# A change to a kernel

A Trainium2 kernel in Tile. Each change is traced through the code before it is run; then its result is given, and at the end why.

## The inputs

From the reference program:

~~~python
D_MODEL = 1024
BATCH = 1
SEQ = 512
DEPTH = 2
EXPAND = 2
D_INNER = EXPAND * D_MODEL
CHUNK = 128
NORM_EPS = 1e-6
S5_WIDTH = D_INNER // 2
S5_GROUP = 16
S5_GROUPS = S5_WIDTH // S5_GROUP
S5_STATE = 64
SSD_WIDTH = D_INNER - S5_WIDTH
SSD_HEAD_DIM = 64
SSD_HEADS = SSD_WIDTH // SSD_HEAD_DIM
SSD_GROUPS = 2
SSD_REP = SSD_HEADS // SSD_GROUPS
SSD_STATE = 128
SSD_CONV = 4
SSD_CONV_DIM = SSD_WIDTH + 2 * SSD_GROUPS * SSD_STATE
AB_PROJ = D_INNER + S5_WIDTH + SSD_CONV_DIM + SSD_HEADS
RET_HEADS = 4
RET_QK_DIM = D_MODEL // RET_HEADS
RET_V_DIM = D_INNER // RET_HEADS
RET_PROJ = 2 * RET_HEADS * RET_QK_DIM + 2 * D_INNER
ROPE_BASE = 10000.0
N_EVEN = (DEPTH + 1) // 2
N_ODD = DEPTH // 2
kernel_name = 's5_ssd_retention_hybrid'
F32 = jnp.float32
_first_inputs = setup_inputs
_narrow_inputs = setup_inputs
~~~

The reference program's inputs, by name, type and shape:

~~~text
x: float32 [1, 512, 1024]
layer_norm_w: float32 [2, 1024]
ab_w_in: float32 [1, 1024, 4624]
s5_lam_re: float32 [1, 64, 64]
s5_lam_im: float32 [1, 64, 64]
s5_log_dt: float32 [1, 64]
s5_b_re: float32 [1, 64, 64, 16]
s5_b_im: float32 [1, 64, 64, 16]
s5_c_re: float32 [1, 64, 16, 64]
s5_c_im: float32 [1, 64, 16, 64]
s5_d: float32 [1, 1024]
s5_glu_w: float32 [1, 1024, 1024]
s5_glu_b: float32 [1, 1024]
ssd_conv_w: float32 [1, 4, 1536]
ssd_conv_b: float32 [1, 1536]
ssd_dt_bias: float32 [1, 16]
ssd_a_log: float32 [1, 16]
ssd_d: float32 [1, 16]
ssd_norm_w: float32 [1, 1024]
ab_w_out: float32 [1, 2048, 1024]
ret_w_in: float32 [1, 1024, 6144]
ret_gn_w: float32 [1, 2048]
ret_gn_b: float32 [1, 2048]
ret_w_out: float32 [1, 2048, 1024]
final_norm_w: float32 [1024]
~~~

## The kernel

This version passes the check below. Parts that the changes do not touch are left out, as marked.

~~~python
import math
from contextlib import ExitStack, contextmanager
import numpy as np
import concourse.bass as bass
import concourse.tile as tile
from concourse import mybir
from concourse.masks import make_identity
from concourse._compat import with_exitstack
F32 = mybir.dt.float32
F32R = mybir.dt.float32r
I32 = mybir.dt.int32
AF = mybir.ActivationFunctionType
ALU = mybir.AluOpType
P = 128
SEQ = 512
D = 1024
KD = D // P
EPS = 1e-6
NC4 = SEQ // P
T5 = 8
NK = SEQ // T5
# ... lines 22 to 36 stand in the diff
LN2_LO = -2.12194440e-4
TWO_PI_1 = 6.28125
TWO_PI_2 = 0.0019350051879882812
TWO_PI_3 = 2.0 * math.pi - 6.28125 - 0.0019350051879882812
@with_exitstack
def trunk_kernel(ctx: ExitStack, tc: tile.TileContext, a: dict, out: bass.AP):
    nc = tc.nc
    vec, act, pool, pe, sp = nc.vector, nc.scalar, nc.gpsimd, nc.tensor, nc.sync
    cp = ctx.enter_context(tc.tile_pool(name="cp", bufs=1))
    wq = ctx.enter_context(tc.tile_pool(name="wq", bufs=2))
    hp = ctx.enter_context(tc.tile_pool(name="hp", bufs=1))
    wp = ctx.enter_context(tc.tile_pool(name="wp", bufs=2))
    tp = ctx.enter_context(tc.tile_pool(name="tp", bufs=1))
    sv = ctx.enter_context(tc.tile_pool(name="sv", bufs=1))
    sm = ctx.enter_context(tc.tile_pool(name="sm", bufs=1))
    pp = ctx.enter_context(tc.tile_pool(name="pp", bufs=4, space=bass.MemoryType.PSUM))
    dp = ctx.enter_context(tc.tile_pool(name="dp", bufs=1, space=bass.MemoryType.DRAM))
    def acc(name):
        return pp.tile([P, 512], F32, name=name, tag="acc", bufs=3)
    def aux(name, tag="a"):
        return pp.tile([P, 512], F32, name=name, tag=tag, bufs=2 if tag == "a" else 3)
    def const(name, shape, src=None):
        t = cp.tile(shape, F32, name=name)
        if src is not None:
            sp.dma_start(t, src)
        return t
    wcount = [0]
    wdma = {}
    def after(name):
        return tc.issue_after(wdma[name])
    @contextmanager
    def rank(v):
        old = tc.cur_priority
        tc.cur_priority = v
        yield
        tc.cur_priority = old
    def rank_w():
        wcount[0] += 1
        return rank(-2000000 + 20 * wcount[0])
    def rank_e():
        return rank(-1000000 + 20 * wcount[0])
    def ld_w(src, name, halves=1, ahead=0):
        raw = wp.tile([P, KD, P], F32, name=name + "w", tag="raw", bufs=3)
        with rank(tc.cur_priority - ahead):
# ... lines 81 to 88 stand in the diff
                act.activation(h[:, k:k + n], raw[:, k:k + n], AF.Copy)
                vec.tensor_tensor(lo[:, k:k + n], raw[:, k:k + n], h[:, k:k + n].bitcast(F32), op=ALU.subtract)
        return h, lo
    def mm3(ps, w, xh, xl, ks=range(KD), start=True, stop=True):
        wh, wl = w
        ks = list(ks)
        for i, k in enumerate(ks):
            pe.matmul(ps, wh[:, k, :], xh[k], start=start and i == 0, stop=False)
            pe.matmul(ps, wh[:, k, :], xl[k], start=False, stop=False)
            pe.matmul(ps, wl[:, k, :], xh[k], start=False, stop=stop and i == len(ks) - 1)
    def split(src, th, tl):
        act.activation(th, src, AF.Copy)
        vec.tensor_tensor(tl, src, th.bitcast(F32), op=ALU.subtract)
    lnw = const("lnw", [P, 2, KD])
    ident = cp.tile([P, P], F32, name="ident")
    make_identity(nc, ident)
    ones = cp.tile([P, 1], F32, name="ones")
    vec.memset(ones, 1.0)
    def rsqrt_col(parts, n, name):
        r = sm.tile([P, 8], F32, name=name, tag="rs_col", bufs=2)
        st, ms, ms8, y, t, u = (r[:, i:i + 1] for i in range(6))
        vec.tensor_scalar(st, parts[0], n * EPS, None, op0=ALU.add)
        for p in parts[1:-1]:
            vec.tensor_tensor(st, st, p, op=ALU.add)
        vec.tensor_scalar(ms, st, parts[-1], 1.0 / n, op0=ALU.add, op1=ALU.mult)
        vec.tensor_scalar(y.bitcast(I32), ms.bitcast(I32), 1, None, op0=ALU.logical_shift_right)
        vec.tensor_scalar(ms8, ms, -1.0 / 8192, None, op0=ALU.mult)
        vec.tensor_scalar(y.bitcast(I32), y.bitcast(I32), -1.0, 1597463007.0, op0=ALU.mult, op1=ALU.add)
        vec.scalar_tensor_tensor(t, y, y, ms, op0=ALU.mult, op1=ALU.mult)
        vec.scalar_tensor_tensor(u, t, -3.0, y, op0=ALU.add, op1=ALU.mult)
        vec.scalar_tensor_tensor(t, u, u, ms, op0=ALU.mult, op1=ALU.mult)
        vec.scalar_tensor_tensor(y, t, -12.0, u, op0=ALU.add, op1=ALU.mult)
        vec.scalar_tensor_tensor(t, y, y, ms8, op0=ALU.mult, op1=ALU.mult)
        vec.scalar_tensor_tensor(u, t, 768.0 / 8192, y, op0=ALU.add, op1=ALU.mult)
        return u
    def rsqrt_small(y, ss, n, name, w=4):
        ms = sm.tile([P, w], F32, name=name + "ms", tag="rs_ms", bufs=2, padded_shape=[P, 4])
        vec.tensor_scalar(ms, ss, 1.0 / n, EPS, op0=ALU.mult, op1=ALU.add)
        yi = sm.tile([P, w], I32, name=name + "yi", tag="rs_yi", bufs=2, padded_shape=[P, 4])
        vec.tensor_scalar(yi, ms.bitcast(I32), 1, None, op0=ALU.logical_shift_right)
        vec.tensor_scalar(yi, yi, -1.0, 1597463007.0, op0=ALU.mult, op1=ALU.add)
        cur = yi.bitcast(F32)
        for it in range(3):
            t = sm.tile([P, w], F32, name=f"{name}t{it}", tag="rs_t", bufs=2, padded_shape=[P, 4])
# ... lines 133 to 136 left out
    def rstd(sqs, n, name, bc):
        ps = aux(name + "ps")
        for c in range(NC4):
            for i, s in enumerate(sqs):
                pe.matmul(ps[:, c:c + 1], s[:, c * P:(c + 1) * P], ones,
                          start=i == 0, stop=i == len(sqs) - 1)
        y = sm.tile([P, 4], F32, name=name + "y", tag="rs_y", bufs=4)
        rsqrt_small(y, ps[:, 0:4], n, name)
        pb = aux(name + "pb")
        for c in range(NC4):
            pe.transpose(pb[:, c * P:(c + 1) * P], y[:, c:c + 1].broadcast_to([P, P]), ident)
        act.activation(bc, pb, AF.Copy)
        return y
    def t(tag, name, dt=F32, n=SEQ):
        return (hp if tag in ("x", "m") else tp).tile([P, n], dt, name=name, tag=tag, bufs=BUFS[tag], padded_shape=[P, SEQ + 4 if tag == "p" else SEQ])
    def f(name, shape, dt=F32):
        return tp.tile(shape, dt, name=name, tag="f", bufs=BUFS["f"])
    def big(name, shape):
        return tp.tile(shape, F32, name=name, tag="big", bufs=1)
# ... lines 156 to 169 stand in the diff
            return raw
        def mm1(ps, raw, x):
            for k in range(KD):
                pe.matmul(ps, raw[:, k, :], x[k], start=k == 0, stop=k == KD - 1)
        def proj(src, name, tag="acc", ahead=0):
            ps = acc(name) if tag == "acc" else aux(name, tag)
            if name in SPLIT:
                mm3(ps, ld_w(src, name, ahead=ahead), xh, xl)
            else:
                mm1(ps, ld_raw(src, name, ahead), xn)
            return ps
        warm = aux("warm", "b")
        with rank(-4000000):
            for i in range(WARM):
                pe.matmul(warm[:, 0:P], ones.broadcast_to([P, P]), ones.broadcast_to([P, P]), start=True, stop=True)
            act.activation(sv.tile([P, 1], F32, name="warm_act"), ones, AF.Copy)
        rbc = cp.tile([P, SEQ], F32, name="rbc0")
        with rank(-3000000):
            s5pr = t("m", "s5p", n=192).rearrange("p (i w) -> p i w", w=64)
            sp.dma_start(s5pr, a["s5p"])
            sp.dma_start(lnw, a["lnw"])
            w0 = []
            for k in range(KD):
                sp.dma_start(xs[k], a["xT"][k])
                if k == 0:
                    w0 += [ld_raw(a["w_u"][m], f"u{m}") for m in range(1)]
            w0 += [ld_raw(a["w_u"][m], f"u{m}") for m in range(1, 2)]
            for k in range(KD):
                q = t("p", f"xq{k}")
                act.activation(q, xs[k], AF.Square)
                act.activation(xs[k], xs[k], AF.Identity, scale=lnw[:, 0, k:k + 1])
                if k:
                    vec.tensor_tensor(sq[0], sq[0], q, op=ALU.add)
                sq.append(q)
            pu = [acc(f"u{m}") for m in range(2)]
            for k in range(KD):
                pe.matmul(pu[0], w0[0][:, k, :], xs[k], start=k == 0, stop=k == KD - 1)
            rstd(sq[:1], D, "rs0", rbc)
# ... lines 208 to 227 stand in the diff
                if m > 1:
                    act.activation(ud, sd, AF.Copy)
                else:
# ... lines 231 to 293 stand in the diff
            g = t("v", f"cva{m}")
            with rank_e():
                act.activation(g, ps, AF.Identity, scale=cvw[:, m, 3:4], bias=cvw[:, m, 4:5])
                for j in range(2, -1, -1):
                    d = 3 - j
                    vec.scalar_tensor_tensor(g[:, d:], ps[:, 0:SEQ - d], cvw[:, m, j:j + 1], g[:, d:],
# ... lines 300 to 312 stand in the diff
                pe.matmul(ps_cb[:, gr * P:(gr + 1) * P], bT[gr][:, cs], cT[gr][:, cs], start=True, stop=True)
            cbn = t("s", f"cbn{c}").rearrange("p (i g l) -> p i g l", i=2, g=2)
            cbm, bn = cbn[:, 0], cbn[:, 1]
            vec.tensor_tensor(cbm, ps_cb[:, 0:256].rearrange("p (g l) -> p g l", g=2),
                              tri.unsqueeze(1).broadcast_to([P, 2, P]), op=ALU.mult)
            if c < NC4 - 1:
                ps_b = aux(f"pb{c}", "b")
                for gr in range(2):
                    pe.transpose(ps_b[:, gr * P:(gr + 1) * P], bT[gr][:, cs], ident)
                act.activation(bn.rearrange("p g l -> p (g l)"), ps_b[:, 0:256], AF.Copy)
            for gr in range(2):
                hs = slice(8 * gr, 8 * gr + 8)
                xdt = t("v", f"xdt{c}{gr}").rearrange("p (h d) -> p h d", d=64)
                ps_x = aux(f"px{c}{gr}", "b")
                for i in range(4):
# ... lines 328 to 357 stand in the diff
                                             ps_y[:, pr * P:(pr + 1) * P], op0=ALU.mult, op1=ALU.add)
                if c == 0:
                    prev[gr] = t("s", f"prev{gr}")
                    act.activation(prev[gr], ps_s, AF.Copy)
                elif c < NC4 - 1:
                    h_ = prev[gr].rearrange("p (h d) -> p h d", d=64)
                    vec.tensor_tensor(h_, h_, cd[:, c, hs].unsqueeze(2).broadcast_to([P, 8, 64]), op=ALU.mult)
                    vec.tensor_tensor(prev[gr], prev[gr], ps_s, op=ALU.add)
        z_d = dp.tile([16, P, SEQ], F32, name="z_d")
        def gate_in(m):
            ps = proj(a["w_za" if m >= 8 else "w_zb"][m % 8], f"z{m}", ahead=AZ)
            with rank_e():
                zt = t("p", f"z{m}s")
                act.activation(zt, ps, AF.Silu if m in SILU_Z else AF.Copy)
                sp.dma_start(z_d[m], zt)
        y5h, y5l, za = [None] * 8, [None] * 8, [None] * 8
        ybh, ybl = [None] * 8, [None] * 8
        def glu_in(m):
            if za[m - m % 2] is None:
                zp = f(f"za{m}r", [P, 2, SEQ])
                za[m - m % 2:m - m % 2 + 2] = [zp[:, 0], zp[:, 1]]
            zt = za[m]
            sp.dma_start(zt, z_d[8 + m])
# ... lines 381 to 387 stand in the diff
            if m // 2 in GELU_P:
                act.activation(y, y, AF.Gelu_apprx_tanh)
            (pool if m in POOL_Z else vec).tensor_tensor(zt, zt, y, op=ALU.mult)
            split(y, h, lo)
            y5h[m], y5l[m] = h, lo
        def ssd_norm(gr):
            yb = xbc[0:8]
            sqs = []
            for i in range(4):
                m = 4 * gr + i
                zt = t("p", f"zb{m}r")
                sp.dma_start(zt, z_d[m])
                if m not in SILU_Z:
                    act.activation(zt, zt, AF.Silu)
                pool.tensor_tensor(yb[m], yb[m], zt, op=ALU.mult)
                act.activation(zt, yb[m], AF.Square)
                if i:
                    pool.tensor_tensor(sqs[0], sqs[0], zt, op=ALU.add)
                sqs.append(zt)
            rg = t("m", f"rg{gr}")
            rstd(sqs[:1], 512, f"rsg{gr}", rg)
            for i in range(4):
                m = 4 * gr + i
                vec.scalar_tensor_tensor(yb[m], yb[m], chp[:, 1, m:m + 1], rg, op0=ALU.mult, op1=ALU.mult)
# ... lines 412 to 422 stand in the diff
            mm3(ps, ld_w(a["w_glu"][m], f"gl{m}"), y5h, y5l)
            with rank_e():
                sg = t("p", f"sg{m}")
                act.activation(sg, ps, AF.Sigmoid, bias=chp[:, 3, m:m + 1])
                vec.tensor_tensor(sg, sg, za[m], op=ALU.mult)
                h, lo = t("x", f"yah{m}", F32R), t("x", f"yal{m}", F32R)
# ... lines 429 to 449 stand in the diff
        eng.tensor_tensor(t1, xr, yr, op=ALU.mult)
        eng.tensor_tensor(t2, xi, yi, op=ALU.mult)
        eng.tensor_tensor(orr, t1, t2, op=ALU.subtract)
        eng.tensor_tensor(t1, xr, yi, op=ALU.mult)
        eng.tensor_tensor(t2, xi, yr, op=ALU.mult)
        eng.tensor_tensor(oi, t1, t2, op=ALU.add)
    def s5_params(pr):
        W = 64
        cnt = [0]
        scr = [t("m", f"s5scr{i}").rearrange("p (i w) -> p i w", w=W) for i in range(3)]
        scr2 = t("m", "s5scr3").rearrange("p (i w) -> p i w", w=2 * W)
        def s():
# ... lines 462 to 480 left out
        sf, em = exp_parts(pr[:, 2, :])
        dt = s()
        vec.tensor_tensor(dt, em, sf, op=ALU.add)
        lr = s()
        vec.tensor_scalar(lr, pr[:, 0, :], -1e-4, None, op0=ALU.min)
        li = pr[:, 1, :]
        xa = s()
        vec.tensor_tensor(xa, lr, dt, op=ALU.mult)
        sf, em = exp_parts(xa)
        mag = s()
        vec.tensor_tensor(mag, em, sf, op=ALU.add)
# ... lines 492 to 494 left out
        vec.tensor_tensor(th, li, dt, op=ALU.mult)
        n = s()
        vec.tensor_scalar(n, th, 0.5 / math.pi, MAGIC, op0=ALU.mult, op1=ALU.add)
        vec.tensor_scalar(n, n, MAGIC, None, op0=ALU.subtract)
        for cst in (TWO_PI_1, TWO_PI_2, TWO_PI_3):
            vec.scalar_tensor_tensor(th, n, -cst, th, op0=ALU.mult, op1=ALU.add)
        hh = scr2[:, 0]
        vec.tensor_scalar(hh[:, 0:W], th, 0.5, None, op0=ALU.mult)
        vec.scalar_tensor_tensor(n, hh[:, 0:W], -1.0, hh[:, 0:W], op0=ALU.mult, op1=ALU.max)
        vec.tensor_scalar(hh[:, W:], n, -1.0, 0.5 * math.pi, op0=ALU.mult, op1=ALU.add)
        zz = scr2[:, 1]
        vec.tensor_tensor(zz, hh, hh, op=ALU.mult)
# ... lines 507 to 511 left out
        vec.scalar_tensor_tensor(qq, qq, 1.0, hh, op0=ALU.add, op1=ALU.mult)
# ... lines 513 to 519 left out
        vec.tensor_tensor(nr, cm_, mag, op=ALU.mult)
        vec.tensor_tensor(nr, nr, em1, op=ALU.add)
        vec.tensor_scalar(pw[:, 0, 0, :], nr, 1.0, None, op0=ALU.add)
        den, t1, t2 = s(), s(), s()
        vec.tensor_tensor(den, lr, lr, op=ALU.mult)
        vec.tensor_tensor(t1, li, li, op=ALU.mult)
        vec.tensor_tensor(den, den, t1, op=ALU.add)
        vec.reciprocal(den, den)
# ... lines 528 to 530 left out
        vec.tensor_tensor(t1, nr, lr, op=ALU.mult)
        vec.tensor_tensor(t2, ai, li, op=ALU.mult)
        vec.tensor_tensor(t1, t1, t2, op=ALU.subtract)
        vec.tensor_tensor(cf[:, 0, :], t1, den, op=ALU.mult)
        vec.tensor_tensor(t1, ai, lr, op=ALU.mult)
        vec.tensor_tensor(t2, nr, li, op=ALU.mult)
        vec.tensor_tensor(t1, t1, t2, op=ALU.add)
# ... lines 538 to 540 left out
        for n_ in (1, 2, 4):
            base = pw[:, n_ - 1, :, :]
            sh_ = [P, n_, W]
            cmul(vec, (pw[:, n_:2 * n_, 0, :], pw[:, n_:2 * n_, 1, :]),
                 (pw[:, 0:n_, 0, :], pw[:, 0:n_, 1, :]),
                 (base[:, 0, :].unsqueeze(1).broadcast_to(sh_), base[:, 1, :].unsqueeze(1).broadcast_to(sh_)),
                 sh_, "pw", (cm1[:, 0:n_, :], cm2[:, 0:n_, :]))
        al = f("s5al", [P, 8, 2, 32])
        sb = [P, 8, 32]
        cmul(vec, (al[:, :, 0, :], al[:, :, 1, :]),
             (pw[:, :, 0, 32:64], pw[:, :, 1, 32:64]),
             (cf[:, 0, 32:64].unsqueeze(1).broadcast_to(sb), cf[:, 1, 32:64].unsqueeze(1).broadcast_to(sb)),
             sb, "al", (cm1[:, :, 0:32], cm2[:, :, 0:32]))
        pws = sv.tile([P, 2, 8, 2, 32], F32, name="s5pws")
        pool.memset(pws[:, :, 0, 0, :], 1.0)
        pool.memset(pws[:, :, 0, 1, :], 0.0)
        for par in range(2):
            q = slice(64 * par, 64 * par + 64)
            act.activation(pws[0:64, par, 1:8], pw[q, 0:7, :, 0:32], AF.Copy)
            for c in range(2):
                act.activation(pws[64:128, par, 1:8, c], pw[q, 0:7, c, 0:32], AF.Copy, scale=1.0 - 2.0 * c)
        al_d = dp.tile([8, 2, 64, 2, 32], F32, name="al_d")
        for h in range(2):
            sp.dma_start(al_d[:, :, :, h].rearrange("k c x f -> x (k c) f"),
                         al[64 * h:64 * h + 64].rearrange("p k c f -> p (k c) f"))
        m8 = sv.tile([P, 32], F32, name="s5m8")
        vec.tensor_tensor(m8, mag[:, 0:32], mag[:, 0:32], op=ALU.mult)
        for _ in range(2):
            vec.tensor_tensor(m8, m8, m8, op=ALU.mult)
        rot = big("rot", [P, 2, 32, NK])
# ... lines 571 to 588 left out
        for _ in range(3):
# ... lines 590 to 593 left out
        while n < NK:
# ... lines 595 to 597 left out
            for k0 in range(0, n, 16):
                nn = min(16, n - k0)
                sh = [P, 32, nn]
                cc, cs_ = (lv[:, i].unsqueeze(2).broadcast_to(sh) for i in range(2))
                xr, xi = (rot[:, i, :, k0:k0 + nn] for i in range(2))
# ... lines 603 to 608 left out
    def s5_setup(s5):
        kd = dp.tile([4, P, 2, 256], F32, name="kd")
        zt = f("s5z", [P, 2, P])
        pool.memset(zt, 0.0)
        for j in range(4):
            sp.dma_start(kd[j, :, :, 0:P], zt)
        cf = s5["cf"]
        sH = [P, 16, 16]
        bAh, bd = [], []
        for ci in range(2):
            x = t("m", f"s5bA{ci}").rearrange("p (g c) -> p g c", c=16)
            sp.dma_start(x, a["s5bA"][:, ci])
            bAh.append(x)
        cm = t("m", "s5cm").rearrange("p (i g c) -> p i g c", i=2, c=16)
        for gh in range(2):
            gl = slice(16 * gh, 16 * gh + 16)
            c0 = cf[:, 0, gl].unsqueeze(2).broadcast_to(sH)
            c1 = cf[:, 1, gl].unsqueeze(2).broadcast_to(sH)
            d = [t("m", f"s5bd{gh}{par}").rearrange("p (g c) -> p g c", c=32) for par in range(2)]
            for par in range(2):
                pool.memset(d[par][:, :, 16 - 16 * par:32 - 16 * par], 0.0)
            for ci in range(2):
                pool.tensor_tensor(cm[:, 0], c0, bAh[ci][:, gl], op=ALU.mult)
                pool.tensor_tensor(cm[:, 1], c1, bAh[1 - ci][:, gl], op=ALU.mult)
                for par in range(2):
                    q = slice(64 * par, 64 * par + 64)
                    pool.tensor_tensor(d[par][64 * ci:64 * ci + 64, :, 16 * par:16 * par + 16], cm[q, ci], cm[q, 1 - ci],
                                       op=ALU.subtract if ci else ALU.add)
            bd.append(d)
        y_d = dp.tile([8, P, SEQ], F32, name="y_d")
        o_d = dp.tile([4, 4, P, SEQ], F32, name="o_d")
        eye, dK = const("eye", [P, 16], a["eye"]), const("dK", [P, 8], a["dK"])
        s5.update(eye=eye, dK=dK, kd=kd, bd=bd, y_d=y_d, o_d=o_d, X={}, U={}, y={}, os={})
    def s5_state(s5, u_d, j):
        rot = s5["rot"]
        U = f(f"U{j}", [P, 16, NK])
        for tt in range(T5):
            sp.dma_start(U[16 * tt:16 * tt + 16],
                         u_d[tt, 256 * j:256 * j + 256, :].rearrange("(g c) k -> c g k", c=16))
        pss = [aux(f"S{j}{c}") for c in range(2)]
        for par in range(2):
            g0 = 16 * j + 8 * par
            al, b, tm = (f(f"{n}{j}{par}", [P, 2, 8, 2, 32]) for n in ("al", "b", "tm"))
            for tt in range(T5):
                src = s5["al_d"][T5 - 1 - tt, :, g0:g0 + 8].rearrange("c g h f -> c (g h f)")
                sp.dma_start(al[16 * tt:16 * tt + 16].rearrange("p c g h f -> p c (g h f)"),
                             src.partition_broadcast(16))
            sp.dma_start(b, a["s5bP"][j, par])
# ... lines 657 to 670 left out
        act.activation(mg, s5["m8"][:, g8].unsqueeze(2).broadcast_to([P, 8, NK]), AF.Copy)
# ... lines 672 to 688 left out
        X = (gt[0], mg)
# ... lines 690 to 693 left out
        s5["X"][j], s5["U"][j] = X, U
    def s5_kern(s5, j):
        pws, kd, bd = (s5[k] for k in ("pws", "kd", "bd"))
        sh = [P, 4, T5, 16]
        s5["os"][j] = []
        o_d = s5["o_d"]
        ct = t("m", f"ct{j}").rearrange("p (i r g c) -> p i r g c", i=2, r=2, c=16)
        sp.dma_start(ct, a["s5c"][j])
        for hf in range(2):
            gs = slice(8 * j + 4 * hf, 8 * j + 4 * hf + 4)
            os = []
            for par in range(2):
                o, tm = t("m", f"O{j}{hf}{par}"), t("m", f"ot{j}{hf}{par}")
                for c, x in enumerate((o, tm)):
                    pool.tensor_tensor(x.rearrange("p (g k c) -> p g k c", g=4, c=16),
                                       ct[:, c, par, 4 * hf:4 * hf + 4].unsqueeze(2).broadcast_to(sh),
                                       pws[:, par, :, c, gs].rearrange("p k g -> p g k").unsqueeze(3).broadcast_to(sh),
                                       op=ALU.mult)
                pool.tensor_tensor(o, o, tm, op=ALU.add)
                sp.dma_start(o_d[j, 2 * hf + par], o)
                os.append(o.rearrange("p (g l) -> p g l", g=4))
            s5["os"][j].append(os)
    def s5_taps(s5, j):
        kd, bd = s5["kd"], s5["bd"]
        ps_k = aux(f"K{j}")
        for hf, os in enumerate(s5["os"][j]):
            for i in range(4):
                gp = 8 * j + 4 * hf + i
                for par in range(2):
                    pe.matmul(ps_k[32 * i:32 * i + 32, hf * P:(hf + 1) * P], bd[gp // 16][par][:, gp % 16, :],
                              os[par][:, i], start=par == 0, stop=par == 1)
        ks = t("m", f"ks{j}", n=2 * P).rearrange("p (g l) -> p g l", g=2)
        act.activation(ks.rearrange("p g l -> p (g l)"), ps_k[:, 0:256], AF.Copy)
        for hf in range(2):
            vec.scalar_tensor_tensor(ks[:, hf, 0:16], s5["eye"], s5["dK"][:, 2 * j + hf:2 * j + hf + 1],
                                     ks[:, hf, 0:16], op0=ALU.mult, op1=ALU.add)
        sp.dma_start(kd[j, :, :, P:], ks)
    def s5_out(s5, j):
        kd, y_d, X, U = s5["kd"], s5["y_d"], s5["X"][j], s5["U"][j]
        O = []
        for qt in range(4):
            o = t("m", f"Or{j}{qt}")
            sp.dma_start(o, s5["o_d"][j, qt])
            O.append(o.rearrange("p (g l) -> p g l", g=4))
        Tp = []
        for hf in range(2):
            x = f(f"T{j}{hf}", [P, 8, P])
            for tt in range(T5):
                src = kd[j, :, hf, P - 16 * tt:2 * P - 16 * tt].rearrange("(q c) l -> c q l", c=16)
                sp.dma_start(x[16 * tt:16 * tt + 16], src)
            Tp.append(x)
        ysb = [t("m", f"ysb{j}{th}").rearrange("p (t i c) -> p t i c", t=4, c=16) for th in range(2)]
        for hf in range(2):
            ps_y = aux(f"Y{j}{hf}")
            for i in range(4):
                for par in range(2):
                    q = slice(64 * par, 64 * par + 64)
                    dst = ps_y[q, i * P:(i + 1) * P]
# ... lines 752 to 754 left out
            for th in range(2):
                act.activation(ysb[th][:, :, 4 * hf:4 * hf + 4, :],
                               ps_y.rearrange("p (i t c) -> p t i c", i=4, t=T5)[:, 4 * th:4 * th + 4], AF.Copy)
        y = [t("m", f"y5{j}{par}") for par in range(2)]
        for th in range(2):
            ps_t = aux(f"Yt{j}{th}")
            for i in range(4):
                pe.transpose(ps_t[:, i * P:(i + 1) * P], ysb[th][:, i].rearrange("p i c -> p (i c)"), ident)
            for par in range(2):
                act.activation(y[par].rearrange("p (k t) -> p t k", t=T5)[:, 4 * th:4 * th + 4, :],
                               ps_t.rearrange("p (t r k) -> p t r k", t=4, r=2)[:, :, par, :],
                               AF.Copy if j in GELU_P else AF.Gelu_apprx_tanh)
        for par in range(2):
            if j in KEEP:
                s5["y"][2 * j + par] = y[par]
            else:
                sp.dma_start(y_d[2 * j + par], y[par])
    def layer1():
        gnp = const("gnp", [P, 2, 16], a["gnp"])
# ... lines 774 to 780 stand in the diff
            w = lnw[:, 1, k:k + 1]
            h, lo, s = t("m", f"hh{k}", F32R), t("m", f"hl{k}", F32R), t("p", f"hs{k}")
            with rank_e():
                act.activation(h, hT[k], AF.Identity, scale=w)
                vec.scalar_tensor_tensor(lo, hT[k], w, h.bitcast(F32), op0=ALU.mult, op1=ALU.subtract)
            act.activation(s, hT[k], AF.Square)
            if k:
                pool.tensor_tensor(sq[0], sq[0], s, op=ALU.add)
            hh.append(h), hl.append(lo), sq.append(s)
        rnat = cp.tile([P, 4], F32, name="rnat")
        y_ = rstd(sq[:1], D, "rs1", rbc)
        vec.tensor_copy(rnat, y_)
        vec.tensor_tensor(cosT, cosT, rbc, op=ALU.mult)
        vec.tensor_tensor(sinT, sinT, rbc, op=ALU.mult)
        def proj(src, name, tag="acc"):
            ps = acc(name) if tag == "acc" else aux(name, tag)
            mm3(ps, ld_w(src, name), hh, hl)
            return ps
        def rot(h, which):
            pe_, po_ = (proj(a["w_qk"][h, which, i], f"qk{h}{which}{i}", "b" if h == 0 and which else "acc")
                        for i in range(2))
            r = []
            for i, (x0, x1, op) in enumerate(((pe_, po_, ALU.subtract), (po_, pe_, ALU.add))):
                t1, t2 = t("v", f"rt{h}{which}{i}"), t("v", f"ru{h}{which}{i}")
                vec.tensor_tensor(t1, x0, cosT, op=ALU.mult)
                vec.tensor_tensor(t2, x1, sinT, op=ALU.mult)
                pool.tensor_tensor(t1, t1, t2, op=op)
                th, tl = t("x", f"rh{h}{which}{i}", F32R), t("x", f"rl{h}{which}{i}", F32R)
                n = SEQ - P if which else SEQ
                split(t1[:, 0:n], th[:, 0:n], tl[:, 0:n])
                r.append((th, tl, t1))
# ... lines 812 to 819 left out
        def qkv(h):
            q = rot(h, 0)
            k = rot(h, 1)
            ps = [acc(f"v{h}{c}") if c < 3 else aux(f"v{h}{c}") for c in range(NC4)]
            for qd in range(4):
                wh, wl = (q.rearrange("p k m -> p (k m)").rearrange("p (i n) -> p i n", n=512)
                          for q in ld_w(a["w_v"][h, qd].rearrange("p i (j m) -> p (i j) m", m=P), f"v{h}{qd}"))
                for c in range(NC4):
                    cs = slice(c * P, (c + 1) * P)
                    for i in range(2):
                        kk = 2 * qd + i
                        pe.matmul(ps[c], hh[kk][:, cs], wh[:, i, :], start=kk == 0, stop=False)
                        pe.matmul(ps[c], hh[kk][:, cs], wl[:, i, :], start=False, stop=False)
                        pe.matmul(ps[c], hl[kk][:, cs], wh[:, i, :], start=False, stop=kk == KD - 1)
            v = []
            for c in range(NC4):
                x = t("v", f"v{h}{c}s")
                mu = sm.tile([P, 1], F32, name=f"mu{h}{c}", tag="mu", bufs=4)
                act.activation(x, ps[c], AF.Identity, scale=rnat[:, c:c + 1], accum_out=mu)
                vec.tensor_scalar(mu, mu, -1.0 / 512, None, op0=ALU.mult)
                if c < NC4 - 1:
                    th, tl = t("x", f"vh{h}{c}", F32R), t("x", f"vl{h}{c}", F32R)
                    act.activation(th, x, AF.Identity, bias=mu)
                    vec.scalar_tensor_tensor(tl, x, mu, th.bitcast(F32), op0=ALU.add, op1=ALU.subtract)
                    v.append((th, tl))
                else:
                    vec.tensor_scalar(x, x, mu, None, op0=ALU.add)
                    v.append((None, None, x))
            sc = []
            for s in range(NC4):
                n = SEQ - s * P
                x = t("m", f"sc{h}{s}")
                pss = aux(f"sc{h}{s}p", "b")
                for i in range(2):
                    mmx(pss[:, 0:n], k[i], q[i], slice(s * P, (s + 1) * P), slice(s * P, SEQ), i == 0, i == 1)
                vec.tensor_tensor(x[:, 0:n], pss[:, 0:n], dect[h][:, 0:n], op=ALU.mult)
                if s < NC4 - 1:
                    th, tl = t("x", f"sh{h}{s}", F32R), t("x", f"sl{h}{s}", F32R)
                    split(x[:, 0:n], th[:, 0:n], tl[:, 0:n])
                    sc.append((th, tl))
                else:
                    sc.append((None, None, x))
            o, sqs = [], []
            for vt in range(4):
                pso = aux(f"o{h}{vt}p", "b")
                for s in range(NC4):
                    n = SEQ - s * P
                    mmx(pso[:, s * P:], v[s], sc[s], slice(vt * P, (vt + 1) * P), slice(0, n), s == 0, s == NC4 - 1)
                if vt % 2 == 0:
                    op = f(f"o{h}{vt}", [P, 2, SEQ])
                x, sx = op[:, vt % 2], t("p", f"os{h}{vt}")
                act.activation(x, pso, AF.Copy)
# ... lines 872 to 874 left out
                o.append(x), sqs.append(sx)
# ... lines 876 to 881 left out
        def gate(h, o):
            yh, yl = [], []
            for vt in range(4):
                m = 4 * h + vt
                ps = proj(a["w_g"][m], f"g{m}")
# ... lines 887 to 891 left out
                split(g, th, tl)
                yh.append(th), yl.append(tl)
            return yh, yl
        o0 = qkv(0)
        o1 = qkv(1)
        g0 = gate(0, o0)
        g1 = gate(1, o1)
        yh, yl = g0[0] + g1[0], g0[1] + g1[1]
        for m in range(KD):
            ps = acc(f"out{m}")
            mm3(ps, ld_w(a["w_o1a"][m], f"out{m}"), yh, yl)
            with rank_e():
                vec.tensor_tensor(hT[m], hT[m], ps, op=ALU.add)
        o2 = qkv(2)
        o3 = qkv(3)
        fin = [[t("v", f"fin{c}{i}") for i in range(2)] for c in range(NC4)]
        for c in range(NC4):
            for i in range(2):
                pst = aux(f"ft{c}{i}")
                for k in range(4):
                    pe.transpose(pst[:, k * P:(k + 1) * P], hT[4 * i + k][:, c * P:(c + 1) * P], ident)
                act.activation(fin[c][i], pst, AF.Copy)
        fnw = [t("v", f"fnw{i}") for i in range(2)]
        g2 = gate(2, o2)
        for i in range(2):
            with after("g11"):
                sp.dma_start(fnw[i], a["fnw"][:, i * 512:(i + 1) * 512])
        g3 = gate(3, o3)
        yh, yl = g2[0] + g3[0], g2[1] + g3[1]
        ss = sv.tile([P, NC4, 4], F32, name="ss")
# ... lines 922 to 927 left out
        psn = [acc(f"on{c}") if c < 3 else aux(f"on{c}") for c in range(NC4)]
        for kq in range(4):
            wh, wl = (q.rearrange("p k m -> p (k m)").rearrange("p (i n) -> p i n", n=512)
                      for q in ld_w(a["w_o1b"][0, kq].rearrange("p i (j m) -> p (i j) m", m=P), f"on{kq}"))
            for c in range(NC4):
                cs = slice(c * P, (c + 1) * P)
# ... lines 934 to 941 left out
        for kq in range(4):
            raw = wp.tile([P, 2, 512], F32, name=f"om{kq}w", tag="raw", bufs=3)
# ... lines 944 to 949 left out
        for c in range(NC4):
            cs = slice(c * P, (c + 1) * P)
            ps = acc(f"om{c}")
            parts = (full,) if c < NC4 - 1 else (slice(0, 256), slice(256, 512))
# ... lines 954 to 970 left out
def _layout(i):
# ... lines 972 to 978 left out
    r["w_u"] = _tiles(w[:, 2048:3072], KD, 8)
# ... lines 980 to 1003 left out
    r["w_o0"] = _tiles(x(i["ab_w_out"])[0], 16, 8).reshape(8, P, 2, 8, P).transpose(0, 2, 1, 3, 4)
# ... lines 1005 to 1017 left out
    dec = np.stack([np.where(dd >= 0, (1.0 - 2.0 ** (-5.0 - h)) ** np.maximum(dd, 0) / 16.0, 0.0)
# ... lines 1019 to 1035 left out
~~~

## The check

Each version is built for the chip and then run in the instruction-level simulator with its race detector on. The run must end, and the outputs must be finite and agree with the reference within bounds. A version can fail by a data race, a semaphore race, a deadlock, NaN or inf, wrong values, a read of memory that it has not written, or a refusal by the build. The simulator fills memory that was never written with NaN and refuses most reads of bytes that still belong to an earlier tile. Tile gives a tile its slot at its first write; tiles of one tag take their slots in the order in which the code first writes them, while other ready work may be reordered; a deadlock over slots is found when the kernel is built. The race detector takes semaphore waits and drains, with what follows from them, as order. Queue order serves between TensorE's matmuls and transposes, except in the row-tile case below; on another engine it does not order a compute instruction's write after an earlier compute instruction's read, whatever the distance. It also counts as data races, when nothing orders them, two engines on one PSUM bank and 32-partition quadrant, reads included; two matmuls from different row tiles of one tiling mode into one bank and quadrant; and two Pool instructions in which different Q7 cores both read or both write the same 16 partitions, the cores being counted from each operand's start partition. A wait on an engine's compute instruction covers its earlier compute instructions. Most reads of SBUF or PSUM bytes last written under another tensor's name are refused, padding included.

## Change 1, to the kernel above

~~~diff
--- before.py
+++ after.py
@@ -22,15 +22,15 @@
 BUFS = {'x': 16, 'v': 17, 'm': 20, 's': 4, 'p': 5, 'f': 8}
 POOL_P = ((1, 1), (2, 1), (3, 1))
 WARM = 11
-SPLIT = [f"z{m}" for m in range(16)] + ["xbc5", "xbc4", "xbc6", "xbc7"]
-SILU_Z = (4, 1, 9, 10, 6, 11, 0, 15, 12, 14, 13, 5)
+SPLIT = [f"z{m}" for m in range(16)] + [f"u{m}" for m in range(2, 8)]
+SILU_Z = tuple(range(8, 16))
 GELU_P = ()
 AX, AZ = 200, 600
 KEEP = (2, 3)
 POOL_Z = (7,)
 VEC_X = ((0, 0), (1, 0), (0, 1), (1, 1))
-ORDER = """x10 b0 x8 d0 x11 a0 x9 k0 a1 x0 b1 x1 z9 x2 k1 x3 z11 z2 a2 b2 x5 z8 x7 k2 z10 x4 a3 x6 b3 s0 z0 k3 c0 z14 s1
- c1 c2 z1 z3 z15 p0 z4 p1 s2 z12 p4 c3 z5 p2 z13 p6 s3 p3 p7 z6 p5 n0 z7 n1"""
+ORDER = """x8 x10 d0 x9 x11 q0 x0 x1 x2 x3 e0 b0 x4 x5 x6 x7 w0 a0 s0 u2 u3 k0 b1 s1 z0 z1 a1 c0 s2 z2 z3 u4 u5 k1 b2
+ s3 z4 z5 a2 c1 z6 z7 n0 n1 u6 u7 k2 b3 a3 c2 o0 o1 z8 z9 z10 z11 k3 o2 o3 c3 z12 z13 z14 z15 o4 o5 p0 p1 p2 p3 o6 o7 p4 p5 p6 p7"""
 MAGIC = 12582912.0
 LOG2E = 1.4426950408889634
 LN2_HI = 0.693359375
@@ -81,8 +81,8 @@
             wdma[name] = sp.dma_start(raw, src).ins
         return split_w(raw, name, halves)
     def split_w(raw, name, halves=1):
-        h = wq.tile([P, KD, P], F32R, name=name + "h", tag="wh", bufs=3)
-        lo = wq.tile([P, KD, P], F32R, name=name + "l", tag="wl", bufs=3)
+        h = wq.tile([P, KD, P], F32R, name=name + "h", tag="wh", bufs=2)
+        lo = wq.tile([P, KD, P], F32R, name=name + "l", tag="wl", bufs=2)
         n = KD // halves
         with rank_w():
             for k in range(0, KD, n):
@@ -156,14 +156,14 @@
     hT = []
     def layer0():
         sq = []
-        xn = [t("v", f"xn{k}") for k in range(KD)]
+        xn = [t("v" if k == KD - 1 else "x", f"xn{k}") for k in range(KD)]
         xs = [t("m", f"x{k}") for k in range(KD)]
         xh, xl = [], []
         wr = [0]
         def ld_raw(src, name, ahead=0):
             tag = ("raw", "wh", "wl")[wr[0] % 3]
             wr[0] += 1
-            raw = (wp if tag == "raw" else wq).tile([P, KD, P], F32, name=name + "w", tag=tag, bufs=3)
+            raw = (wp if tag == "raw" else wq).tile([P, KD, P], F32, name=name + "w", tag=tag, bufs=3 if tag == "raw" else 2)
             wcount[0] += 1
             with rank(tc.cur_priority - ahead):
                 wdma[name] = sp.dma_start(raw, src).ins
@@ -208,20 +208,19 @@
             mm1(pu[1], w0[1], xs)
             for k in range(KD):
                 vec.tensor_tensor(xn[k], xs[k], rbc, op=ALU.mult)
-        for k in range(KD):
-            h, lo = t("x", f"xh{k}", F32R), t("x", f"xl{k}", F32R)
-            split(xn[k], h, lo)
-            xh.append(h), xl.append(lo)
+        tri = const("tri", [P, P], a["tri"])
+        hpar = const("hpar", [P, 2, 16], a["hpar"])
+        cvw = const("cvw", [P, 12, 5], a["cvw"])
+        chp = const("chp", [P, 4, KD], a["chp"])
+        s5 = {}
         u_d = dp.tile([T5, D, NK], F32, name="u_d")
-        for m in range(8):
-            if m == 0:
-                s5 = s5_params(s5pr)
-            if m == 5:
-                tri = const("tri", [P, P], a["tri"])
-                hpar = const("hpar", [P, 2, 16], a["hpar"])
-                cvw = const("cvw", [P, 12, 5], a["cvw"])
-                chp = const("chp", [P, 4, KD], a["chp"])
-            ps = proj(a["w_u"][m], f"u{m}", "b" if 3 <= m < 6 else "acc") if m > 1 else pu[m]
+        def parts(_):
+            for k in range(KD):
+                h, lo = t("x", f"xh{k}", F32R), t("x", f"xl{k}", F32R)
+                split(xn[k], h, lo)
+                xh.append(h), xl.append(lo)
+        def s5_in(m):
+            ps = proj(a["w_u"][m], f"u{m}") if m > 1 else pu[m]
             with rank_e():
                 us = t("p", f"us{m}")
                 ud, sd = us.rearrange("p (t k) -> p t k", t=T5), ps.rearrange("p (k t) -> p t k", t=T5)
@@ -231,63 +230,70 @@
                     vec.tensor_tensor(ud, sd, rbc.rearrange("p (k t) -> p t k", t=T5), op=ALU.mult)
                 sp.dma_start(u_d[:, m * P:(m + 1) * P, :].rearrange("t c k -> c t k"),
                              us.rearrange("p (t k) -> p t k", t=T5))
-        ps_dt = acc("dt")
-        raw = wp.tile([P, KD, 16], F32, name="dtw", tag="raw", bufs=3, padded_shape=[P, KD, P])
-        sp.dma_start(raw, a["w_dt"])
-        for k in range(KD):
-            pe.matmul(ps_dt[0:16], raw[:, k], xn[k], start=k == 0, stop=k == KD - 1)
+        def s5_begin(_):
+            s5.update(s5_params(s5pr))
+            s5_setup(s5)
+        s5_in(0)
+        s5_in(1)
         sA = [P, NC4, 16]
-        vT = t("s", "vT")[0:16]
-        dtt = t("s", "dtt")[:, 0:384].rearrange("p (i c h) -> p i c h", i=6, c=NC4)
-        with rank_e():
-            act.activation(vT, ps_dt[0:16], AF.Copy)
-        ps_v = aux("ps_v")
-        for c in range(NC4):
-            pe.transpose(ps_v[:, c * 16:(c + 1) * 16], vT[:, c * P:(c + 1) * P], ident[0:16, 0:16])
-        v = dtt[:, 0]
-        vec.tensor_tensor(v, ps_v[:, 0:64].rearrange("p (c i) -> p c i", c=NC4),
-                          hpar[:, 0, :].unsqueeze(1).broadcast_to(sA), op=ALU.add)
-        e = dtt[:, 1]
-        vec.scalar_tensor_tensor(e, v, -1.0, v, op0=ALU.mult, op1=ALU.max)
-        act.activation(e, e, AF.Exp, scale=-1.0)
-        ea = sv.tile([P, 16], F32, name="ea")
-        act.activation(ea, hpar[:, 1, :], AF.Exp)
-        s_ = dtt[:, 2]
-        vec.tensor_scalar(s_, e, 2.0, None, op0=ALU.add)
-        vec.reciprocal(s_, s_)
-        vec.tensor_tensor(s_, s_, e, op=ALU.mult)
-        z = dtt[:, 3]
-        vec.tensor_tensor(z, s_, s_, op=ALU.mult)
-        q = dtt[:, 4]
-        vec.tensor_scalar(q, z, 1.0 / 15, None, op0=ALU.mult)
-        for n in (13, 11, 9, 7, 5, 3):
-            vec.scalar_tensor_tensor(q, q, 1.0 / n, z, op0=ALU.add, op1=ALU.mult)
-        vec.scalar_tensor_tensor(q, q, 1.0, s_, op0=ALU.add, op1=ALU.mult)
-        vec.tensor_scalar(v, v, 0.0, None, op0=ALU.max)
         dtn = sv.tile(sA, F32, name="dtn")
-        vec.scalar_tensor_tensor(dtn, q, 2.0, v, op0=ALU.mult, op1=ALU.add)
-        da = dtt[:, 5]
-        vec.scalar_tensor_tensor(da, dtn, -1.0, ea.unsqueeze(1).broadcast_to(sA), op0=ALU.mult, op1=ALU.mult)
+        dda = sv.tile(sA, F32, name="dda")
+        def steps(_):
+            ps_dt = acc("dt")
+            raw = wp.tile([P, KD, 16], F32, name="dtw", tag="raw", bufs=3, padded_shape=[P, KD, P])
+            sp.dma_start(raw, a["w_dt"])
+            for k in range(KD):
+                pe.matmul(ps_dt[0:16], raw[:, k], xn[k], start=k == 0, stop=k == KD - 1)
+            vT = t("s", "vT")[0:16]
+            dtt = t("s", "dtt")[:, 0:384].rearrange("p (i c h) -> p i c h", i=6, c=NC4)
+            with rank_e():
+                act.activation(vT, ps_dt[0:16], AF.Copy)
+            ps_v = aux("ps_v")
+            for c in range(NC4):
+                pe.transpose(ps_v[:, c * 16:(c + 1) * 16], vT[:, c * P:(c + 1) * P], ident[0:16, 0:16])
+            v = dtt[:, 0]
+            vec.tensor_tensor(v, ps_v[:, 0:64].rearrange("p (c i) -> p c i", c=NC4),
+                              hpar[:, 0, :].unsqueeze(1).broadcast_to(sA), op=ALU.add)
+            e = dtt[:, 1]
+            vec.scalar_tensor_tensor(e, v, -1.0, v, op0=ALU.mult, op1=ALU.max)
+            act.activation(e, e, AF.Exp, scale=-1.0)
+            ea = sv.tile([P, 16], F32, name="ea")
+            act.activation(ea, hpar[:, 1, :], AF.Exp)
+            s_ = dtt[:, 2]
+            vec.tensor_scalar(s_, e, 2.0, None, op0=ALU.add)
+            vec.reciprocal(s_, s_)
+            vec.tensor_tensor(s_, s_, e, op=ALU.mult)
+            z = dtt[:, 3]
+            vec.tensor_tensor(z, s_, s_, op=ALU.mult)
+            q = dtt[:, 4]
+            vec.tensor_scalar(q, z, 1.0 / 15, None, op0=ALU.mult)
+            for n in (13, 11, 9, 7, 5, 3):
+                vec.scalar_tensor_tensor(q, q, 1.0 / n, z, op0=ALU.add, op1=ALU.mult)
+            vec.scalar_tensor_tensor(q, q, 1.0, s_, op0=ALU.add, op1=ALU.mult)
+            vec.tensor_scalar(v, v, 0.0, None, op0=ALU.max)
+            vec.scalar_tensor_tensor(dtn, q, 2.0, v, op0=ALU.mult, op1=ALU.add)
+            vec.scalar_tensor_tensor(dda, dtn, -1.0, ea.unsqueeze(1).broadcast_to(sA), op0=ALU.mult, op1=ALU.mult)
         nacs = sv.tile(sA, F32, name="nacs")
-        dcd = sv.tile([P, 2, NC4, 16], F32, name="dcd")
-        ds, cd = dcd[:, 0], dcd[:, 1]
+        dcd = sv.tile([P, 3, NC4, 16], F32, name="dcd")
+        ds, cd, ec = dcd[:, 0], dcd[:, 1], dcd[:, 2]
         at_d = dp.tile([NC4, 16, P], F32, name="at_d")
         def decay(_):
             ps_a = aux("ps_a")
-            pe.matmul(ps_a[:, 0:64], tri, da.rearrange("p c h -> p (c h)"), start=True, stop=True)
-            pe.matmul(ps_a[:, 64:128], ones.broadcast_to([P, P]), da.rearrange("p c h -> p (c h)"), start=True, stop=True)
+            pe.matmul(ps_a[:, 0:64], tri, dda.rearrange("p c h -> p (c h)"), start=True, stop=True)
+            pe.matmul(ps_a[:, 64:128], ones.broadcast_to([P, P]), dda.rearrange("p c h -> p (c h)"), start=True, stop=True)
             vec.tensor_scalar(nacs.rearrange("p c h -> p (c h)"), ps_a[:, 0:64], -1.0, None, op0=ALU.mult)
             vec.tensor_tensor(ds.rearrange("p c h -> p (c h)"), ps_a[:, 64:128], nacs.rearrange("p c h -> p (c h)"), op=ALU.add)
             vec.tensor_copy(cd.rearrange("p c h -> p (c h)"), ps_a[:, 64:128])
+            vec.tensor_copy(ec.rearrange("p c h -> p (c h)"), ps_a[:, 0:64])
             dcf = dcd.rearrange("p i c h -> p (i c h)")
             act.activation(dcf, dcf, AF.Exp)
+            vec.tensor_tensor(ds, ds, dtn, op=ALU.mult)
             ps_at = aux("ps_at")
             for c in range(NC4):
-                pe.matmul(ps_at[0:16, c * P:(c + 1) * P], da[:, c, :], tri, start=True, stop=True)
+                pe.matmul(ps_at[0:16, c * P:(c + 1) * P], dda[:, c, :], tri, start=True, stop=True)
             aT = t("s", "aT")[0:16].rearrange("p (c l) -> p c l", c=NC4)
             vec.tensor_copy(aT.rearrange("p c l -> p (c l)"), ps_at[0:16])
             sp.dma_start(at_d.rearrange("c h l -> h c l"), aT)
-        s5_setup(s5)
         xbc = [None] * 12
         def conv(m):
             ps = proj(a["w_xbc"][m], f"xbc{m}", ahead=AX)
@@ -300,13 +306,9 @@
                                              op0=ALU.mult, op1=ALU.add)
             act.activation(g, g, AF.Silu)
             xbc[m] = g
-        y_d = s5["y_d"]
         prev = [None, None]
-        ssdb = []
         def ssd(c):
-            if c == 0:
-                ssdb.append(big("ssdb", [P, 4, 8, P]))
-            sb, yb, bT, cT = ssdb[0], xbc[0:8], xbc[8:10], xbc[10:12]
+            yb, bT, cT = xbc[0:8], xbc[8:10], xbc[10:12]
             cs = slice(c * P, (c + 1) * P)
             ps_cb = aux(f"cb{c}", "b")
             for gr in range(2):
@@ -328,30 +330,32 @@
                     pe.transpose(ps_x[:, i * P:(i + 1) * P], xbc[4 * gr + i][:, cs], ident)
                 vec.tensor_tensor(xdt, ps_x.rearrange("p (h d) -> p h d", d=64),
                                   dtn[:, c, hs].unsqueeze(2).broadcast_to([P, 8, 64]), op=ALU.mult)
-                abc = sb[:, 2 * gr]
-                sp.dma_start(abc, at_d[c, hs, :].partition_broadcast(P))
-                dec = sb[:, 2 * gr + 1]
-                for i in range(8):
-                    act.activation(dec[:, i, :], abc[:, i, :], AF.Abs, bias=nacs[:, c, 8 * gr + i:8 * gr + i + 1])
-                act.activation(dec, dec, AF.Exp, scale=-1.0)
-                vec.tensor_tensor(dec, dec, cbm[:, gr, :].unsqueeze(1).broadcast_to([P, 8, P]), op=ALU.mult)
                 if c < NC4 - 1:
                     xds = t("v", f"xds{c}{gr}")
-                    pool.tensor_tensor(xds.rearrange("p (h d) -> p h d", d=64), xdt,
-                                       ds[:, c, hs].unsqueeze(2).broadcast_to([P, 8, 64]), op=ALU.mult)
+                    vec.tensor_tensor(xds.rearrange("p (h d) -> p h d", d=64), ps_x.rearrange("p (h d) -> p h d", d=64),
+                                      ds[:, c, hs].unsqueeze(2).broadcast_to([P, 8, 64]), op=ALU.mult)
                     ps_s = aux(f"st{c}{gr}", "b")
                     pe.matmul(ps_s, bn[:, gr, :], xds, start=True, stop=True)
                 if c > 0:
-                    act.activation(abc, abc, AF.Exp)
-                    pool.tensor_tensor(abc, abc, cT[gr][:, cs].unsqueeze(1).broadcast_to([P, 8, P]), op=ALU.mult)
+                    ps_o = aux(f"yo{c}{gr}", "b")
+                    pe.matmul(ps_o, cT[gr][:, cs], prev[gr], start=True, stop=True)
+                    yo = t("v", f"yos{c}{gr}")
+                    vec.tensor_tensor(yo.rearrange("p (h d) -> p h d", d=64), ps_o.rearrange("p (h d) -> p h d", d=64),
+                                      ec[:, c, hs].unsqueeze(2).broadcast_to([P, 8, 64]), op=ALU.mult)
+                dec = tp.tile([P, 8, P], F32, name=f"dec{c}{gr}", tag="g", bufs=3)
+                sp.dma_start(dec, at_d[c, hs, :].partition_broadcast(P))
+                for i in range(8):
+                    act.activation(dec[:, i, :], dec[:, i, :], AF.Abs, bias=nacs[:, c, 8 * gr + i:8 * gr + i + 1])
+                act.activation(dec, dec, AF.Exp, scale=-1.0)
+                vec.tensor_tensor(dec, dec, cbm[:, gr, :].unsqueeze(1).broadcast_to([P, 8, P]), op=ALU.mult)
                 ps_y = aux(f"y{c}{gr}", "b")
                 for pr in range(4):
+                    if c > 0:
+                        pe.matmul(ps_y[:, pr * P:(pr + 1) * P], yo[:, pr * P:(pr + 1) * P], ident, start=True, stop=False)
                     for hh in range(2):
                         i = 2 * pr + hh
-                        o = ps_y[64 * hh:64 * hh + 64, pr * P:(pr + 1) * P]
-                        pe.matmul(o, xdt[:, i, :], dec[:, i, :], start=True, stop=c == 0)
-                        if c > 0:
-                            pe.matmul(o, prev[gr][:, 64 * i:64 * i + 64], abc[:, i, :], start=False, stop=True)
+                        pe.matmul(ps_y[64 * hh:64 * hh + 64, pr * P:(pr + 1) * P], xdt[:, i, :], dec[:, i, :],
+                                  start=c == 0, stop=True)
                 for pr in range(4):
                     m = 4 * gr + pr
                     vec.scalar_tensor_tensor(yb[m][:, cs], xbc[m][:, cs], chp[:, 0, m:m + 1],
@@ -381,7 +385,7 @@
             y = s5["y"].get(m)
             if y is None:
                 y = t("m", f"y5{m}r")
-                sp.dma_start(y, y_d[m])
+                sp.dma_start(y, s5["y_d"][m])
             h, lo = t("m", f"y5h{m}", F32R), t("m", f"y5l{m}", F32R)
             if 8 + m not in SILU_Z:
                 act.activation(zt, zt, AF.Silu)
@@ -412,11 +416,21 @@
                 h, lo = t("v", f"ybh{m}", F32R), t("s" if m == 7 else "v", f"ybl{m}", F32R)
                 split(yb[m], h, lo)
                 ybh[m], ybl[m] = h, lo
+        h_d = dp.tile([KD, P, SEQ], F32, name="h_d")
+        def out_b(m):
+            ps = acc(f"ob{m}")
+            mm3(ps, ld_w(a["w_o0"][m, 1], f"ob{m}"), ybh, ybl)
+            with rank_e():
+                x = t("p", f"hb{m}")
+                with after(f"ob{m}"):
+                    sp.dma_start(x, a["xT"][m])
+                vec.tensor_tensor(x, ps, x, op=ALU.add)
+                sp.dma_start(h_d[m], x)
         stage = dict(a=lambda j: s5_state(s5, u_d, j), b=lambda j: s5_kern(s5, j), c=lambda j: s5_out(s5, j),
-                     k=lambda j: s5_taps(s5, j), d=decay, s=ssd, x=conv, z=gate_in, p=glu_in, n=ssd_norm)
+                     k=lambda j: s5_taps(s5, j), d=steps, e=decay, q=s5_begin, w=parts, u=s5_in,
+                     s=ssd, x=conv, z=gate_in, p=glu_in, n=ssd_norm, o=out_b)
         for o in ORDER.split():
             stage[o[0]](int(o[1:]))
-        yb = xbc[0:8]
         yah, yal = [], []
         for m in range(8):
             ps = acc(f"gl{m}")
@@ -429,21 +443,16 @@
                 split(sg, h, lo)
             yah.append(h), yal.append(lo)
         for m in range(KD):
-            ps = acc(f"ob{m}")
-            mm3(ps, ld_w(a["w_o0"][m, 1], f"ob{m}"), ybh, ybl)
+            ps = acc(f"oa{m}")
+            mm3(ps, ld_w(a["w_o0"][m, 0], f"oa{m}"), yah, yal)
             with rank_e():
                 if m % 2 == 0:
                     xp = f(f"h{m}", [P, 2, SEQ])
                 x = xp[:, m % 2]
-                with after(f"ob{m}"):
-                    sp.dma_start(x, a["xT"][m])
+                with after(f"oa{m}"):
+                    sp.dma_start(x, h_d[m])
                 vec.tensor_tensor(x, ps, x, op=ALU.add)
                 hT.append(x)
-        for m in range(KD):
-            ps = acc(f"oa{m}")
-            mm3(ps, ld_w(a["w_o0"][m, 0], f"oa{m}"), yah, yal)
-            with rank_e():
-                vec.tensor_tensor(hT[m], hT[m], ps, op=ALU.add)
     def cmul(eng, o, x, y, shape, name, conj_tmp):
         (orr, oi), (xr, xi), (yr, yi) = o, x, y
         t1, t2 = conj_tmp
@@ -774,7 +783,7 @@
         tab = big("tab", [P, 8, SEQ])
         cosT, sinT, rbc = tab[:, 0], tab[:, 1], tab[:, 6]
         dect = [tab[:, 2 + h] for h in range(4)]
-        with after("ob4"):
+        with after("oa0"):
             sp.dma_start(tab[:, 0:6], a["tab"])
         hh, hl, sq = [], [], []
         for k in range(KD):
~~~

### Trace

1. Hunks in order.
- Constants: SPLIT, SILU_Z and ORDER change; BUFS does not.
- `split_w`: tags `wh`, `wl` go from 3 to 2 slots.
- `xn` 0..6 move from tag `v` to tag `x`; `ld_raw` takes matching bufs.
- The split of xn becomes stage `w` (parts), u becomes `s5_in`, and consts come earlier.
- dt becomes stage `d` (steps), decay `e`, params plus setup `q`. `da` becomes `dda` in pool sv; dcd gains a third plane `ec`.
- `ssd`: ssdb goes; `dec` uses tag `g`, 3 slots. The inter-chunk term becomes ps_o, yo and an identity matmul.
- `out_b` writes `h_d`; the final loop reads it. `after("oa0")` replaces `after("ob4")`.

2. Tag `x`, 16 slots. Seven xn are live when `w0` asks for sixteen xh/xl, 23 in all. Does that block? 9 slots are free at the start. Trip k takes two and, once `split(xn[k], h, lo)` has read it, frees xn[k], if nobody reads xn later.
Readers of xn: `steps` (d0, before w0) and `mm1` for names outside SPLIT, which are xbc only. x8 to x11 and x0 to x7 all precede w0. z and u2..u7 are in SPLIT and read xh, xl.
At k=0, 9 are free; after trip 0, 8; at k=3, 6; at k=7, 9-14+7=2, just enough. xn[7] sits in `v`. It fits exactly. yah/yal reuse `x` after z15, the last xh reader.

3. Are xh, xl filled before use? The first SPLIT proj is u2, after w0. u0, u1 use `pu[m]`. Yes.

4. Tag `v`, 17 slots: xn7 plus 12 cva is 13 before w0, then 12. In ssd a (c, gr) takes at most xdt, xds, yos: 15, and the next gr waits for earlier releases only. In n0 and n1, 8 yb stay and 9 are free; each m takes two and frees one: 8,7,6,5,4,3,2, and m=7 takes one `v` and one `s`. No deficit.

5. Tag `s`, 4 slots: vT, dtt, aT end before s0, prev holds two, cbn one or two. `da` lived in dtt; dda is in sv, so decay, now far later, does not pin dtt. Closed.

6. Tag `m`, 20 slots. Around a1: bd 4, the O tiles of b1 4, and X0, two tiles if they are in `m`: 10 held. Old a3 held bd 4 and X0, X1, X2: 10 likewise; if X is elsewhere, old a0 held O 4 and bd 4, as new a1 does. New a2 and a3 hold O, bd and one X, again 10. c0 adds Or 4, ysb 2, y 2, which are released by its own matmuls. In glu, p0..p7 give 16 h/l, with four kept y; at p3 that is 8+4+1, and a kept y is freed as each of p4..p7 ends. a's scratch lines are left out, but its room is not smaller than before.

7. Stage order against data. a0 reads u_d channels 0..255 (m=0,1, written at once); u2,u3 precede a1; u4,u5 precede a2; u6,u7 precede a3. al_d comes from q0. n0 follows z7 and s3. p0 follows z15, and y_d rows 0..3 come from c0, c1. o0 follows n1. k0 follows b0; s0 follows e0. Nothing is read early.
SILU_Z is 8..15: gate_in applies Silu to 8..15, and `if 8 + m not in SILU_Z` skips it. For 0..7 ssd_norm applies it. Each z gets it once.

8. Values in ssd. `dcf` now holds total-minus-cumsum, total and cumsum, all exponentiated; `ds` is then multiplied by dtn. xds = ps_x*ds equals the old xdt*ds. ps_o = cT.T @ prev is [l, hd], times ec[l, h]; yo.T @ ident is [hd, l], the old second matmul's result. The decay in `dec` is now done in place, bias by head as before.
prev: at c=1, ps_o reads prev[gr] before `vec.tensor_tensor(h_, h_, cd...)`; Tile orders write after read. c=3 reads and does not update.

9. has_written. For c>0 the identity matmul has start=True over all 128 partitions, columns pr*128..+127; then both 64-partition matmuls have start=False. The Trainium skill's PSUM page says first_mm clears the whole bank's bits but not data, so pr=1's start clears bits for pr=0, whose sums are complete. Its own columns' bits are set in all four quadrants, so both halves add. At c=0 each half starts itself in different quadrants. All have K=128, so one row tile; queue order serves.

10. Bank tags: a 2, b 3, acc 3 is still eight. In one gr, ps_x is freed by xdt and xds, ps_o by yo; ps_s lasts to the prev update, after ps_y. So ps_s plus ps_y are two of three `b`. No cycle.
Every new VectorE operation has one PSUM input. ps_x is read by xdt and xds on one engine. Operands all start at partition 0.

11. h_d: out_b loads xT into hb, adds ps, stores `h_d[m]`; `sp.dma_start(x, h_d[m])` loads it under Tile's DRAM tracking. All eight m are written in o0..o7. Then hT = xT + ob + oa, as before. wdma keys `ob{m}`, `oa{m}` and `oa0` exist because ld_w runs first. Tag `f`: 4 za pairs and 4 h pairs make 8, and U, T are done by c3.

12. `big`: rot, then tab; rot's last readers are in a3, before tab's write. The three `g` tiles are released by ps_y matmuls. `wh`/`wl` with two slots: mm3 needs one of each, and slots are taken in the code order of first writes. No deadlock.

13. Space. Growth: g 3*4096=12288, wq minus 2*4096=8192, dda 256, dcd 256: +4608. Visible sum before: raw 12288, wq 24576, x 32768, m 40960, v 34816, s 8192, p about 10400, f 32768, big 16384 = 213152; cp about 3936, sv 5408, sm 512: about 223008. After: about 227616. The skill's 208 KiB (212992) is below the passing sum, so the build does not apply that figure here; 224 KiB is 229376, which is 1760 above this sum before any DMA scratch or other reserve is taken off. Left-out allocations (cf, lv and pw's home) are not visible, so the total cannot be closed; pw at 4096 bytes would equal one `f` slot. This stays the main doubt, with no overflow shown.

14. Removed pool operations in ssd leave fewer Pool neighbours; setup's sequence after params is unchanged. No leftover use of `da`, `ssdb`, `y_d` or the outer `yb` is visible.

15. Forecast: no fault found. The riskiest new access is xh/xl reusing xn's slots, closed by the exact count in step 2 and the ORDER that puts all mm1 readers before w0. The remaining risk is the SBUF total, a build refusal.

Verdict before the run: it passes the check (chance of passing: 80 in 100).

### Result

The version passed the check. It also gave the right result on a Trainium2 chip.

## Why change 1 passed

A near version deadlocked:

~~~text
DeadlockException: Deadlock detected!
Tile xl7_862 (needed by I-864, InstTensorTensor from kernel.py::101) is waiting for a slot of tag 'x' of pool 'hp' (bufs=16); all of that tag's slots are held by xh0_833, xh1_837, xh2_841, xh3_845, xh4_849, xh5_853, xh6_857, xh7_861, xl0_834, xl1_838, xl2_842, xl3_846, xl4_850, xl5_854, xl6_858, xn7_96.
Tile z0h_1274 (needed by I-1276, InstActivation from kernel.py::89) is waiting for a slot of tag 'wh' of pool 'wq' (bufs=2); all of that tag's slots are held by u2h_1057, u3h_1091.
[cut]
~~~

From that version to this one:

~~~diff
--- before.py
+++ after.py
@@ -157,5 +157,5 @@
     def layer0():
         sq = []
-        xn = [t("x", f"xn{k}") for k in range(KD)]
+        xn = [t("v" if k == KD - 1 else "x", f"xn{k}") for k in range(KD)]
         xs = [t("m", f"x{k}") for k in range(KD)]
         xh, xl = [], []
~~~

Tag `x` has 16 slots. Seven xn tiles sit there when `parts` starts, leaving 9 free. Each trip takes two slots (xh, xl), and `split(xn[k], h, lo)` is the last reader of xn[k], so one slot returns. Before the trip for k=7, 9-14+7=2 are free, exactly what xh7 and xl7 need. `"v" if k == KD - 1 else "x"` keeps xn7 out of the tag. ORDER puts every stage that reads xn through `mm1` or `steps` (d0, x0 to x11) before w0; u2 to u7 and all z are in SPLIT and use xh and xl.

The near version put all eight xn in `x`: 8 free, then 8-14+7=1. xh7 takes it. The message lists eight xh, xl0 to xl6 and xn7, 16 in all, with xl7, needed by I-864, waiting for a slot. That VectorE subtract in `split` also reads xn7, so it waits for a slot that xn7 cannot give up until it has run. The second line, z0h behind u2h and u3h, is likely a consequence: u2's and u3's matmuls need xl[7].

The deciding rule, a tile holding its slot until its last access, comes from Tile and is confirmed by the message's slot list. The build found that deadlock, so the near version gave no program.

The trace in hindsight. Step 2 decided it, and its counts hold.

Step 6 is false: "Old a3 held bd 4". Taps use `bd[gp // 16]`, so the first pair ends at k1, before old a3: bd holds 2. "again 10" is also false for new a2 and a3: 2+4+2=8. If X is in `m`, the tiles listed for the a stages peak at 8 before and 10 now (a1), so "its room is not smaller than before" was not shown; the pass shows it fits. "released by its own matmuls" is also false for c0's two y tiles: `sp.dma_start(y_d[2 * j + par], y[par])` is their last reader.

Step 10, "Every new VectorE operation has one PSUM input": `vec.tensor_tensor(ds, ds, dtn, op=ALU.mult)` has none, which is legal.

Steps 6, 12 and 13 lean on left-out lines. The result settles step 13's space doubt.

To carry over. When tiles that are split in place of a source share the source's tag, count free slots before the last trip, because the last split needs both outputs while its source is still held. Check also that every other reader of the source comes earlier in the stage order.
